# A change to a kernel

A Trainium2 kernel in Tile for eight cores. Each change is traced through the code before it is run; then its result is given, and at the end why.

## The inputs

From the reference program:

~~~python
D_MODEL = 1024
BATCH = 1
SEQ = 256
DEPTH = 1
D_MIX = D_MODEL
N_MIXERS = 4
GROUP_W = D_MIX // N_MIXERS
CONF_KERNEL = 31
CONF_GROUPS = 4
GN_EPS = 1e-5
SCONV_KERNEL = 3
ATT_HEADS = 4
HEAD_DIM = GROUP_W // ATT_HEADS
MOBA_BLOCK = 256
MOBA_TOP_K = 3
Q_BLOCK = 128
LRU_BLOCKS = 4
LRU_BLOCK_W = GROUP_W // LRU_BLOCKS
LRU_CONV = 4
LRU_C = 8.0
D_FF = 4 * D_MODEL
RMS_EPS = 1e-6
CONF_COLS = 2 * GROUP_W
SC_COLS = 3 * GROUP_W
ATT_COLS = 3 * GROUP_W
LRU_COLS = 2 * GROUP_W
IN_COLS = CONF_COLS + SC_COLS + ATT_COLS + LRU_COLS
kernel_name = "hybrid_parallel_groups_moba_rglru_conv"
_drawn_inputs = setup_float32
def setup_float32(seed: int = 0) -> dict:
    key = jax.random.key(0)
    ks = jax.random.split(key, 24)
    f32 = jnp.float32
    def nrm(k, shape, scale):
        return jax.random.normal(k, shape, f32) * scale
    def gain(k, shape):
        return 1.0 + 0.05 * jax.random.normal(k, shape, f32)
    u = jax.random.uniform(ks[20], (DEPTH, GROUP_W), f32, 0.9, 0.999)
    base = u ** (1.0 / LRU_C)
    lru_lam = jnp.log(base) - jnp.log1p(-base)
    return {
        "x": jax.random.normal(ks[0], (BATCH, SEQ, D_MODEL), f32),
        "pre_mix_g": gain(ks[1], (DEPTH, D_MODEL)),
        "w_in": nrm(ks[2], (DEPTH, D_MODEL, IN_COLS), D_MODEL ** -0.5),
        "conf_dw_w": nrm(ks[3], (DEPTH, CONF_KERNEL, GROUP_W), CONF_KERNEL ** -0.5),
        "conf_dw_b": nrm(ks[4], (DEPTH, GROUP_W), 0.02),
        "conf_gn_g": gain(ks[5], (DEPTH, GROUP_W)),
        "conf_gn_b": nrm(ks[6], (DEPTH, GROUP_W), 0.02),
        "sconv_w": nrm(ks[7], (DEPTH, SCONV_KERNEL, GROUP_W), SCONV_KERNEL ** -0.5),
        "lru_conv_w": nrm(ks[8], (DEPTH, LRU_CONV, GROUP_W), LRU_CONV ** -0.5),
        "lru_conv_b": nrm(ks[9], (DEPTH, GROUP_W), 0.02),
        "lru_wa": nrm(ks[10], (DEPTH, LRU_BLOCKS, LRU_BLOCK_W, LRU_BLOCK_W), LRU_BLOCK_W ** -0.5),
        "lru_ba": nrm(ks[11], (DEPTH, GROUP_W), 0.02),
        "lru_wx": nrm(ks[12], (DEPTH, LRU_BLOCKS, LRU_BLOCK_W, LRU_BLOCK_W), LRU_BLOCK_W ** -0.5),
        "lru_bx": nrm(ks[13], (DEPTH, GROUP_W), 0.02),
        "lru_lam": lru_lam,
        "w_out": nrm(ks[14], (DEPTH, D_MIX, D_MODEL), D_MIX ** -0.5),
        "post_mix_g": gain(ks[15], (DEPTH, D_MODEL)),
        "pre_mlp_g": gain(ks[16], (DEPTH, D_MODEL)),
        "mlp_w1": nrm(ks[17], (DEPTH, D_MODEL, D_FF), D_MODEL ** -0.5),
        "mlp_w2": nrm(ks[18], (DEPTH, D_FF, D_MODEL), D_FF ** -0.5),
        "post_mlp_g": gain(ks[19], (DEPTH, D_MODEL)),
    }
def setup_float32(seed=0):
    import zlib
    import numpy as np
    out = dict(_drawn_inputs(seed))
    spreads = {}
    factors = {'conf_dw_b': 3.614, 'conf_gn_b': 7.267, 'lru_ba': 59.076, 'lru_bx': 35.296}
    for name, (base, spread) in spreads.items():
        noise = np.random.default_rng([zlib.crc32(name.encode()), seed]).standard_normal(out[name].shape)
        drawn = base * np.exp(spread * noise) if base else spread * noise
        out[name] = __import__('jax').numpy.asarray(drawn.astype(out[name].dtype))
    for name, factor in factors.items():
        out[name] = (out[name] * factor).astype(out[name].dtype)
    return out
def setup_inputs():
    return {k: jnp.asarray(v).astype(jnp.bfloat16) for k, v in setup_float32(0).items()}
~~~

## The kernel

This version passes the check below.

~~~python
import concourse.bass as bass
from concourse import mybir
from concourse.libnrt import ArmIdentity, PhysicalAddress
from concourse.replica_groups import get_dma_mask_from_physical, logical_to_physical_core_id
E = mybir.EngineType
AF = mybir.ActivationFunctionType
OP = mybir.AluOpType
AX = mybir.AxisListType
BF = mybir.dt.bfloat16
F32 = mybir.dt.float32
GROUPS = [list(range(8))]
_RANK = [ArmIdentity(k, n=128).logical % 8 for k in range(128)]
ALIKE = [x for x in range(1, 128) if all(_RANK[k] == _RANK[k ^ x] for k in range(128))]
ARM_ENGINES = [E.PE, E.DVE, E.Activation, E.Pool, E.SP]
NEG = -1.0e30
LN1P = [.9999964239, -.4998741238, .3317990258, -.2407338084, .1676540711, -.0953293897, .0360884937, -.0064535442]
def input_shard_spec():
    a8 = ("core_a", "core_b", "hbm")
    g4 = ("core_a", "core_b")
    vec = (None, g4)
    return {
        "conf_dw_w": (None, None, g4), "conf_dw_b": vec, "conf_gn_g": vec, "conf_gn_b": vec,
        "sconv_w": (None, None, g4), "lru_conv_w": (None, None, g4), "lru_conv_b": vec,
        "lru_wa": (None, g4, None, None), "lru_ba": vec, "lru_wx": (None, g4, None, None),
        "lru_bx": vec, "lru_lam": vec,
        "mlp_w1": (None, None, a8), "mlp_w2": (None, a8, None),
    }
def kernel(tc, ins, outs):
    nc = tc.nc
    V, S, P, T, SY = nc.vector, nc.scalar, nc.gpsimd, nc.tensor, nc.sync
    x = ins["x"][0]
    w_in = ins["w_in"][0]
    with tc.sbuf_pool(name="sb", bufs=1) as sb, tc.psum_pool(name="ps", bufs=1) as pp:
        def st(name, shape, dt=BF):
            return sb.tile(shape, dt, name=name)
        bank = [pp.tile([128, 512], F32, name=f"bank{i}") for i in range(8)]
        def pbf(i):
            return bank[i][:].bitcast(BF)
        xt = st("xt", [128, 2, 1024])
        wt = st("wt", [128, 8, 320])
        wo = st("wo", [128, 8, 1024])
        w1 = st("w1", [128, 8, 512])
        w2 = st("w2", [128, 4, 1024])
        hT = st("hT", [128, 8, 256])
        sqj = st("sqj", [128, 1024])
        sqk = st("sqk", [128, 1024])
        ident = st("ident", [128, 128])
        ones = st("ones", [128, 256])
        tri = st("tri", [128, 128])
        rows = st("rows", [8, 128])
        gcol = st("gcol", [128, 8], F32)
        ss = st("ss", [128, 2], F32)
        mhalf = st("mhalf", [128, 2], F32)
        ss2 = st("ss2", [128, 2], F32)
        rst = st("rst", [128, 2], F32)
        diag = st("diag", [128, 2, 128])
        rbc = st("rbc", [128, 256], F32)
        y = st("y", [128, 256])
        yr = st("yr", [128, 8, 32])
        xres = st("xres", [128, 256])
        xg = st("xg", [128, 256])
        gpm = st("gpm", [128, 256], F32)
        gpl = st("gpl", [128, 256], F32)
        gpo = st("gpo", [128, 256], F32)
        gp2 = st("gp2", [128, 256], F32)
        gall = st("gall", [4, 3, 256])
        gsel = st("gsel", [4, 128])
        msel = st("msel", [128, 32], F32)
        bsel = st("bsel", [128, 128])
        rsel = st("rsel", [128, 2, 32])
        epsn = st("epsn", [128, 1], F32)
        crow = st("crow", [64, 64])
        crov = st("crov", [8, 64])
        crol = st("crol", [8, 64])
        vcol = st("vcol", [128, 16], F32)
        cbias = st("cbias", [128, 1])
        bcg = st("bcg", [128, 1], F32)
        bcol = st("bcol", [128, 1], F32)
        zf = st("zf", [128, 128], F32)
        cp = st("cp", [128, 128], F32)
        crs = st("crs", [8, 64])
        coef = st("coef", [64, 8], F32)
        rstb = st("rstb", [128, 2])
        grb = st("grb", [128, 2])
        lamc = st("lamc", [64, 1])
        ln_ = st("ln_", [64, 8], F32)
        ccol = st("ccol", [128, 64], F32)
        ctap = st("ctap", [128, 32])
        cmat = st("cmat", [128, 64])
        hsel = st("hsel", [128, 2])
        lconv = st("lconv", [128, 16, 64])
        sdiag = st("sdiag", [128, 3, 64])
        ua = st("ua", [128, 256])
        ub = st("ub", [128, 256])
        uc = st("uc", [128, 256])
        zb = st("zb", [128, 288])
        th = st("th", [128, 256])
        sq = st("sq", [128, 128])
        bc = st("bc", [128, 4], F32)
        gv = st("gv", [128, 2], F32)
        gr = st("gr", [128, 2], F32)
        f0 = st("f0", [128, 128], F32)
        f1 = st("f1", [128, 128], F32)
        f2 = st("f2", [128, 128], F32)
        f3 = st("f3", [128, 128], F32)
        f4 = st("f4", [128, 128], F32)
        f5 = st("f5", [128, 128], F32)
        h0 = st("h0", [128, 128], F32)
        hc = st("hc", [128, 1], F32)
        tr = st("tr", [128, 128])
        ti = st("ti", [128, 128])
        xc = st("xc", [128, 128])
        gs = st("gs", [128, 128])
        g1 = st("g1", [128, 128])
        g2 = st("g2", [128, 128])
        g3 = st("g3", [128, 128])
        gg = st("gg", [128, 128])
        wld = st("wld", [64, 2, 64])
        wab = st("wab", [128, 2, 128])
        qa = st("qa", [128, 256])
        ka = st("ka", [128, 256])
        pe_ = st("pexp", [128, 384])
        pt = st("ptT", [128, 384])
        vv = st("vv", [128, 2, 64])
        nm = st("nm", [128, 2], F32)
        sm = st("sm", [128, 2], F32)
        rsm = st("rsm", [128, 2], F32)
        est = st("est", [64, 4], F32)
        sp = st("sp", [128, 4], F32)
        rsl = st("rsl", [128, 2, 32])
        dmy = st("dmy", [128, 2], F32)
        def warm(n, w=256):
            for _ in range(n):
                T.matmul(bank[7][:, 0:w], lhsT=ones[:, 0:128], rhs=ones[:, 0:w], start=True, stop=True)
        with tc.manual_schedule(engines={E.PE, E.DVE, E.Activation, E.Pool, E.SP}):
            V.memset(dmy[:], 1.0)
            V.memset(crow[:], 0.0)
            V.memset(ones[:], 1.0)
            V.memset(crov[:], 0.0)
            V.memset(crol[:], 0.0)
            V.memset(crs[:], 0.0)
            for i in range(8):
                V.memset(coef[:, 4 * (i % 2) + i // 2:4 * (i % 2) + i // 2 + 1], 4.0 * LN1P[i])
            V.memset(epsn[:], 1e-6)
            V.memset(mhalf[:], -0.5)
            V.memset(zb[:], 0.0)
            SY.dma_start(out=xt[:, 0, :], in_=x[0:128, :])
            S.dma_start(out=xt[:, 1, :], in_=x[128:256, :])
            S.activation(dmy[:, 0:1], dmy[:, 0:1], AF.Exp)
            S.dma_start(out=rows[:], in_=ins["pre_mix_g"][0].rearrange("(k p) -> k p", p=128))
            S.dma_start(out=crow[0:31, :], in_=ins["conf_dw_w"][0])
            S.dma_start(out=crow[32:36, :], in_=ins["lru_conv_w"][0])
            pid = SY.partition_id()
            wk = w_in.rearrange("(k p) f -> p k f", p=128)
            wtv = wt[:].rearrange("p k (i f) -> p k i f", i=5)
            base = (pid // 2) * 64
            kd = pid % 2
            first = base + kd * 2048
            second = base + 768 + (1 - kd) * 512
            third = base + 512 + (1 - kd) * 1280
            for i, off in enumerate((first, first + 256, second, second + 256)):
                SY.dma_start(out=wtv[:, :, i], in_=wk[:, :, bass.ds(off, 64)])
            SY.dma_start(out=wld[:, 0, :], in_=ins["lru_wa"][0, 0])
            SY.dma_start(out=wld[:, 1, :], in_=ins["lru_wx"][0, 0])
            SY.dma_start(out=wtv[:, :, 4], in_=wk[:, :, bass.ds(third, 64)])
            P.affine_select(out=ident[:], in_=ones[:, 0:128], pattern=[[-1, 128]], compare_op=OP.is_equal,
                            fill=0.0, base=0, channel_multiplier=1)
            P.dma_start(out=lamc[:], in_=ins["lru_lam"][0].unsqueeze(1))
            P.dma_start(out=crs[0:3, :], in_=ins["sconv_w"][0])
            for i, (dst, nme) in enumerate([(crol, "lru_conv_b"), (crol, "lru_ba"), (crol, "lru_bx"),
                                            (crov, "conf_dw_b"), (crov, "conf_gn_g"), (crov, "conf_gn_b")]):
                P.dma_start(out=dst[i % 3:i % 3 + 1, :], in_=ins[nme][:, :])
            wov = ins["w_out"][0].rearrange("(i g c) d -> i c g d", i=4, g=4)
            wod = wo[:].rearrange("p (g s) d -> p s g d", s=2)
            small = []
            for i, nme in enumerate(["post_mix_g", "pre_mlp_g", "post_mlp_g"]):
                small.append((gall[:, i, :], ins[nme][0].rearrange("(j f) -> j f", j=4)))
            for g_ in range(0, 4, 2):
                for s_, m_, i_ in ((0, 0, 0), (0, 1, 2), (1, 0, 3), (1, 1, 1)):
                    SY.dma_start(out=wod[64 * m_:64 * m_ + 64, s_, g_:g_ + 2], in_=wov[i_, :, g_:g_ + 2])
                    if small:
                        dst, src = small.pop(0)
                        SY.dma_start(out=dst, in_=src)
            w1v = ins["mlp_w1"][0].rearrange("(k p) f -> p k f", p=128)
            w2v = ins["mlp_w2"][0].rearrange("(k p) f -> p k f", p=128)
            for j in range(4):
                V.tensor_copy(gsel[:, 32 * j:32 * j + 32], ident[0:4, j:j + 1].to_broadcast([4, 32]))
            warm(10)
            first_exchange = tc.collective(replica_groups=GROUPS, shared_outs=[yr[:]], sems=1)
            cc = first_exchange.__enter__()
            for aid in tc.SwitchCoreId([E.PE, E.DVE, E.Activation, E.Pool], n=128, alike=ALIKE):
                r = aid.logical % 8
                g, kind = r // 2, r % 2
                def vcols(src):
                    for hh in range(2):
                        T.transpose(pbf(6)[hh * 64:hh * 64 + 64, 512:520], src[:], ident[0:8, 0:8])
                def vcopy():
                    V.tensor_copy(vcol[:, 0:8], pbf(6)[:, 512:520])
                V.memset(rsl[:], 0.0)
                for t in range(2):
                    V.tensor_copy(rsl[:, t, 16 * t:16 * t + 16], ident[:, 16 * r:16 * r + 16])
                if kind == 0:
                    V.memset(cmat[:], -1.0 / 64)
                    V.memset(hsel[:], 0.0)
                    V.memset(cbias[:], 0.0)
                    V.memset(ctap[:], 0.0)
                    V.memset(hsel[0:64, 0:1], 1.0 / 64)
                    V.memset(hsel[64:128, 1:2], 1.0 / 64)
                    V.tensor_tensor(cmat[0:64, :], cmat[0:64, :], ident[0:64, 0:64], op=OP.add)
                    V.tensor_tensor(cmat[64:128, :], cmat[64:128, :], ident[64:128, 64:128], op=OP.add)
                else:
                    V.memset(wab[:], 0.0)
                    V.memset(zf[:], 0.0)
                for t in range(2):
                    V.scalar_tensor_tensor(sqk[:, 0:512], xt[:, t, 0:512], 1.0, xt[:, t, 0:512], op0=OP.mult, op1=OP.mult,
                                           accum_out=ss[:, t:t + 1])
                    S.activation(sqj[:, 0:512], xt[:, t, 512:1024], AF.Square, accum_out=ss2[:, t:t + 1])
                hb = [(0, k) for k in range(4)] + [(1, k) for k in range(3)] + [(4, 0)]
                for t in range(2):
                    for k in range(8):
                        if t == 1 and k == 0:
                            T.transpose(pbf(5)[:, 0:8], rows[:], ident[0:8, 0:8])
                        b, o = hb[k][0], hb[k][1] * 256
                        T.transpose(pbf(b)[:, o + t * 128:o + t * 128 + 128], xt[:, t, k * 128:(k + 1) * 128], ident[:])
                if kind == 1:
                    S.activation(ln_[:, 0:1], lamc[:], AF.Abs)
                    S.activation(ln_[:, 1:2], ln_[:, 0:1], AF.Exp, scale=-1.0)
                V.tensor_copy(gcol[:], pbf(5)[:, 0:8])
                V.tensor_tensor(ss[:], ss[:], ss2[:], op=OP.add)
                def dve_ht(k):
                    b, o = hb[k][0], hb[k][1] * 256
                    V.tensor_scalar(hT[:, k, :], pbf(b)[:, o:o + 256], gcol[:, k:k + 1], None, op0=OP.mult)
                dve_ht(0)
                V.tensor_scalar(rst[:], ss[:], 1.0 / 1024, 1e-6, op0=OP.mult, op1=OP.add)
                P.tensor_tensor(rstb[:], rst[:], mhalf[:], op=OP.pow)
                for k in (1, 2, 3, 7):
                    dve_ht(k)
                for k in (4, 5, 6):
                    S.activation(hT[:, k, :], pbf(1)[:, (k - 4) * 256:(k - 4) * 256 + 256], AF.Copy, scale=gcol[:, k:k + 1])
                if kind == 0:
                    P.memset(tri[:], 0.0)
                    P.affine_select(out=tri[:], in_=tri[:], pattern=[[-1, 128]], compare_op=OP.is_ge,
                                    fill=NEG, base=0, channel_multiplier=1)
                    P.memset(qa[64:65, :], 2.0 ** (-2.0 * (g + 1)))
                    P.iota(ka[64:65, :], pattern=[[1, 256]], base=0, channel_multiplier=0,
                           allow_small_or_imprecise_dtypes=True)
                else:
                    P.tensor_tensor(ln_[:, 2:3], ln_[:, 1:2], ln_[:, 1:2], op=OP.mult)
                    P.tensor_scalar(est[:, 0:4], coef[:, 4:8], ln_[:, 1:2], None, op0=OP.mult)
                    P.tensor_tensor(est[:, 0:4], est[:, 0:4], coef[:, 0:4], op=OP.add)
                    P.tensor_scalar(ln_[:, 3:4], lamc[:], -4.0, 0.0, op0=OP.mult, op1=OP.max)
                    for a_ in (2, 1, 0):
                        P.tensor_scalar(est[:, a_:a_ + 1], est[:, a_ + 1:a_ + 2], ln_[:, 2:3], est[:, a_:a_ + 1],
                                        op0=OP.mult, op1=OP.add)
                    for hh in range(2):
                        P.tensor_scalar(sp[hh * 64:hh * 64 + 64, 0:1], est[:, 0:1], ln_[:, 1:2], ln_[:, 3:4],
                                        op0=OP.mult, op1=OP.add)
                for hh in range(2):
                    T.transpose(pbf(6)[hh * 64:hh * 64 + 64, 0:64], crow[:], ident[0:64, 0:64])
                for j in range(4):
                    for t in range(2):
                        T.matmul(bank[7][32 * j:32 * j + 32, 256:512], lhsT=rsl[:, t, :],
                                 rhs=xt[:, t, 256 * j:256 * j + 256], start=t == 0, stop=t == 1,
                                 tile_position=(0, 32 * j))
                psA, psB = bank[2][:, 0:256], bank[3][:, 0:256]
                V.tensor_copy(ccol[:], pbf(6)[:, 0:64])
                for i, k in enumerate((0, 1, 4, 2, 3, 5, 7, 6)):
                    T.matmul(psA, lhsT=wt[:, k, 0:128], rhs=hT[:, k, :], start=i == 0, stop=i == 7)
                    if i == 4:
                        for t in range(2):
                            T.matmul(bank[5][:, t * 128:t * 128 + 128], lhsT=rstb[:, t:t + 1].to_broadcast([128, 128]),
                                     rhs=ident[:], start=True, stop=True)
                S.copy(rbc[:], bank[5][:, 0:256])
                S.copy(xres[:], bank[7][:, 256:512])
                vcols(crov if kind == 0 else crol)
                def gains(b):
                    for (bk, o), i, dst in zip(b, range(3), (gpm, gpl, gpo)):
                        T.matmul(bank[bk][:, o:o + 256], lhsT=gsel[:], rhs=gall[:, i, :], start=True, stop=True)
                    for (bk, o), i, dst in zip(b, range(3), (gpm, gpl, gpo)):
                        S.copy(dst[:], bank[bk][:, o:o + 256])
                if kind == 0:
                    V.tensor_scalar(ctap[0:64, 0:31], ccol[0:64, 0:31], 0.5, None, op0=OP.mult)
                    V.tensor_scalar(ctap[64:128, 0:30], ccol[64:128, 1:31], 0.5, None, op0=OP.mult)
                    tapv = ctap[:].rearrange("p (i two) -> p i two", two=2)
                    def taps(eng, a_, n_):
                        eng.tensor_tensor(lconv[:, a_:a_ + n_, :], cmat[:].unsqueeze(1).to_broadcast([128, n_, 64]),
                                          tapv[:, a_:a_ + n_, 0:1].to_broadcast([128, n_, 64]), op=OP.mult)
                    taps(P, 4, 6)
                    taps(P, 10, 6)
                    V.tensor_tensor(ua[:], psA, rbc[:], op=OP.mult)
                    taps(V, 0, 4)
                    S.activation(th[0:64, :], ua[64:128, :], AF.Tanh, scale=0.5)
                    for k in range(8):
                        T.matmul(psB, lhsT=wt[:, k, 128:256], rhs=hT[:, k, :], start=k == 0, stop=k == 7)
                    vcopy()
                    V.scalar_tensor_tensor(zb[0:64, 30:286], th[0:64, :], 1.0, ua[0:64, :], op0=OP.add, op1=OP.mult)
                    V.tensor_copy(zb[64:128, 29:285], zb[0:64, 30:286])
                    V.scalar_tensor_tensor(qa[0:64, :], psB[0:64, :], 0.125, rbc[0:64, :], op0=OP.mult, op1=OP.mult)
                    V.tensor_tensor(ka[0:64, :], psB[64:128, :], rbc[64:128, :], op=OP.mult)
                    V.tensor_copy(cbias[0:64, :], vcol[0:64, 0:1])
                    V.tensor_scalar(bc[:, 1:3], vcol[:, 1:3], 0.5, None, op0=OP.mult)
                    V.tensor_copy(rst[:], rstb[:])
                    psc = bank[0][:, 0:128]
                    s0, s1 = bank[1][:, 0:128], bank[2][:, 0:256]
                    for i in range(16):
                        for hh in range(2):
                            T.matmul(bank[0][hh * 64:hh * 64 + 64, 0:128], lhsT=lconv[:, i, :],
                                     rhs=zb[:, 2 * i + 128 * hh:2 * i + 128 * hh + 128], start=i == 0, stop=i == 15)
                        if i == 11:
                            for hh in range(2):
                                T.matmul(bank[5][hh * 64:hh * 64 + 64, 310:311], lhsT=cmat[:], rhs=cbias[:],
                                         start=True, stop=True)
                        if i == 10:
                            T.matmul(s0, lhsT=qa[0:65, 0:128], rhs=ka[0:65, 0:128], start=True, stop=False)
                            T.matmul(s0, lhsT=ident[:], rhs=tri[:], start=False, stop=True)
                            T.matmul(s1, lhsT=qa[0:65, 128:256], rhs=ka[0:65, :], start=True, stop=False)
                            T.matmul(bank[2][:, 128:256], lhsT=ident[:], rhs=tri[:], start=False, stop=True)
                    def values(t):
                        for k in range(8):
                            T.matmul(bank[4][:, t * 64:t * 64 + 64], lhsT=hT[:, k, t * 128:t * 128 + 128],
                                     rhs=wt[:, k, 256:320], start=k == 0, stop=k == 7)
                    values(0)
                    V.tensor_reduce(nm[:, 0:1], s0, axis=AX.X, op=OP.max, negate=True)
                    V.tensor_copy(bcol[:], bank[5][:, 310:311])
                    V.tensor_reduce(nm[:, 1:2], s1, axis=AX.X, op=OP.max, negate=True)
                    V.tensor_tensor(bcg[:], bcol[:], bc[:, 1:2], op=OP.mult)
                    S.activation(pe_[:, 0:128], s0, AF.Exp, bias=nm[:, 0:1], accum_out=sm[:, 0:1])
                    S.activation(sq[:], psc, AF.Square, bias=bcol[:])
                    S.activation(pe_[:, 128:384], s1, AF.Exp, bias=nm[:, 1:2], accum_out=sm[:, 1:2])
                    S.activation(f1[:], psc, AF.Identity, scale=bc[:, 1:2], bias=bcg[:])
                    V.reciprocal(rsm[:, 0:1], sm[:, 0:1])
                    V.tensor_scalar(diag[:, 0, :], ident[:], rsm[:, 0:1], None, op0=OP.mult)
                    T.matmul(bank[5][:, 300:302], lhsT=sq[:], rhs=hsel[:], start=True, stop=True)
                    values(1)
                    V.tensor_scalar(gv[:], bank[5][:, 300:302], 1e-5, None, op0=OP.add)
                    P.tensor_tensor(grb[:], gv[:], mhalf[:], op=OP.pow)
                    warm(1)
                    V.reciprocal(rsm[:, 1:2], sm[:, 1:2])
                    V.tensor_scalar(diag[:, 1, :], ident[:], rsm[:, 1:2], None, op0=OP.mult)
                    for t in range(3):
                        T.matmul(bank[2][:, t * 128:t * 128 + 128], lhsT=pe_[:, t * 128:t * 128 + 128],
                                 rhs=diag[:, (t + 1) // 2, :], start=True, stop=True)
                    for hh in range(2):
                        T.matmul(bank[5][hh * 64:hh * 64 + 64, 0:128], lhsT=grb[:, hh:hh + 1].to_broadcast([128, 64]),
                                 rhs=ident[:], start=True, stop=True)
                    for t in range(2):
                        V.tensor_scalar(vv[:, t, :], bank[4][:, t * 64:t * 64 + 64], rst[:, t:t + 1], None, op0=OP.mult)
                    V.tensor_tensor(f2[:], f1[:], bank[5][:, 0:128], op=OP.mult)
                    S.copy(pt[:], bank[2][:, 0:384])
                    V.tensor_scalar(f4[:], f2[:], bc[:, 2:3], None, op0=OP.add)
                    pso = bank[3][64:128, 0:256]
                    warm(2)
                    T.matmul(pso, lhsT=vv[:, 0, :], rhs=pt[:, 0:256], start=True, stop=False)
                    T.matmul(bank[3][64:128, 128:256], lhsT=vv[:, 1, :], rhs=pt[:, 256:384], start=False, stop=True)
                    S.activation(f3[:], f2[:], AF.Tanh, bias=bc[:, 2:3])
                    S.copy(y[64:128, :], pso)
                    for hh in range(2):
                        q = slice(hh * 64, hh * 64 + 64)
                        V.scalar_tensor_tensor(y[0:64, hh * 128:hh * 128 + 128], f3[q, :], 1.0, f4[q, :],
                                               op0=OP.add, op1=OP.mult)
                    V.tensor_copy(w1[0:64, 0, 0:1], ident[0:64, 0:1])
                    gains(((0, 0), (1, 0), (6, 0)))
                    S.activation(dmy[:, 1:2], dmy[:, 1:2], AF.Abs_reciprocal_sqrt)
                else:
                    for i in range(2):
                        V.tensor_scalar(lconv[0:64, i, :], ident[0:64, 0:64], ccol[0:64, 32 + 2 * i:33 + 2 * i],
                                        None, op0=OP.mult)
                        V.tensor_scalar(lconv[64:128, i, :], ident[64:128, 64:128], ccol[64:128, 33 + 2 * i:34 + 2 * i],
                                        None, op0=OP.mult)
                    vcopy()
                    V.tensor_tensor(zb[0:64, 3:259], psA[0:64, :], rbc[0:64, :], op=OP.mult)
                    T.transpose(pbf(5)[64:128, 600:608], crs[:], ident[0:8, 0:8])
                    V.tensor_copy(vcol[64:128, 8:16], pbf(5)[64:128, 600:608])
                    V.tensor_copy(zb[64:128, 2:258], zb[0:64, 3:259])
                    for i in range(2):
                        S.activation(sdiag[64:128, i, :], ident[64:128, 64:128], AF.Copy, scale=vcol[64:128, 8 + i:9 + i])
                    for k in range(4):
                        T.matmul(psB, lhsT=wt[:, k, 128:256], rhs=hT[:, k, :], start=k == 0, stop=k == 7)
                    for hh in range(2):
                        for i in range(2):
                            T.matmul(bank[6][hh * 64:hh * 64 + 64, 128:256], lhsT=lconv[:, i, :],
                                     rhs=zb[:, 2 * i + 128 * hh:2 * i + 128 * hh + 128], start=i == 0, stop=i == 1)
                    S.activation(xc[:], bank[6][:, 128:256], AF.Identity, bias=vcol[:, 0:1])
                    V.tensor_scalar(bc[:, 0:2], vcol[:, 1:3], 0.5, None, op0=OP.mult)
                    for hh in range(2):
                        q = slice(hh * 64, hh * 64 + 64)
                        V.tensor_copy(wab[q, :, q], wld[:])
                    for hh in range(2):
                        V.tensor_tensor(gs[hh * 64:hh * 64 + 64, :], psA[64:128, hh * 128:hh * 128 + 128],
                                        rbc[64:128, hh * 128:hh * 128 + 128], op=OP.mult)
                    for k in range(4, 8):
                        T.matmul(psB, lhsT=wt[:, k, 128:256], rhs=hT[:, k, :], start=k == 0, stop=k == 7)
                    T.matmul(bank[0][:, 0:128], lhsT=wab[:, 0, :], rhs=xc[:], start=True, stop=True)
                    T.matmul(bank[0][:, 128:256], lhsT=wab[:, 1, :], rhs=xc[:], start=True, stop=True)
                    S.activation(g1[:], gs[:], AF.Square)
                    S.activation(sdiag[64:128, 2, :], ident[64:128, 64:128], AF.Copy, scale=vcol[64:128, 10:11])
                    V.scalar_tensor_tensor(g2[:], g1[:], 1.0 / 0.044715, gs[:], op0=OP.add, op1=OP.mult)
                    S.activation(tr[:], bank[0][:, 0:128], AF.Tanh, scale=0.5, bias=bc[:, 0:1])
                    S.activation(ti[:], bank[0][:, 128:256], AF.Tanh, scale=0.5, bias=bc[:, 1:2])
                    S.activation(g3[:], g2[:], AF.Tanh, scale=0.7978845608028654 * 0.044715)
                    V.tensor_scalar(h0[:], tr[:], 1.0, sp[:, 0:1], op0=OP.add, op1=OP.mult)
                    S.activation(f0[:], h0[:], AF.Exp, scale=-1.0)
                    S.activation(f1[:], h0[:], AF.Tanh)
                    pss, ps3 = bank[1][64:128, 0:256], bank[4][64:128, 0:256]
                    for k in range(8):
                        T.matmul(ps3, lhsT=wt[:, k, 256:320], rhs=hT[:, k, :], start=k == 0, stop=k == 7)
                    P.tensor_tensor(f5[:], ti[:], xc[:], op=OP.mult)
                    P.tensor_tensor(f5[:], f5[:], xc[:], op=OP.add)
                    P.tensor_tensor(f2[:], f0[:], f0[:], op=OP.mult)
                    V.tensor_tensor(ub[64:128, :], psB[0:64, :], rbc[0:64, :], op=OP.mult)
                    V.tensor_tensor(uc[64:128, :], psB[64:128, :], rbc[64:128, :], op=OP.mult)
                    V.scalar_tensor_tensor(gg[:], g3[:], 1.0, gs[:], op0=OP.add, op1=OP.mult)
                    V.tensor_tensor(th[64:128, :], ub[64:128, :], uc[64:128, :], op=OP.mult)
                    V.tensor_tensor_scan(cp[64:128, :], f0[64:128, :], zf[64:128, :], 1.0, op0=OP.mult, op1=OP.add)
                    V.scalar_tensor_tensor(f3[:], f2[:], 1.0, f1[:], op0=OP.add, op1=OP.mult)
                    S.activation(f4[:], f3[:], AF.Sqrt, scale=0.0625)
                    P.tensor_tensor(cp[64:128, :], cp[64:128, :], gg[64:128, :], op=OP.mult)
                    warm(7)
                    T.matmul(pss, lhsT=sdiag[64:128, 2, :], rhs=th[64:128, :], start=True, stop=False)
                    T.matmul(bank[1][64:128, 1:256], lhsT=sdiag[64:128, 1, :], rhs=th[64:128, 0:255], start=False, stop=False)
                    T.matmul(bank[1][64:128, 2:256], lhsT=sdiag[64:128, 0, :], rhs=th[64:128, 0:254], start=False, stop=True)
                    V.tensor_tensor(ub[64:128, :], ps3, rbc[64:128, :], op=OP.mult)
                    S.copy(uc[64:128, :], pss)
                    P.tensor_tensor(y[64:128, :], uc[64:128, :], ub[64:128, :], op=OP.mult)
                    gains(((2, 0), (3, 0), (6, 0)))
                    S.activation(dmy[:, 1:2], dmy[:, 1:2], AF.Abs_reciprocal_sqrt)
                    warm(11)
                    V.tensor_tensor(f2[:], f4[:], f5[:], op=OP.mult)
                    V.tensor_tensor_scan(h0[:], f0[:], f2[:], 0.0, op0=OP.mult, op1=OP.add)
                    V.tensor_copy(hc[64:128, :], h0[0:64, 127:128])
                    V.tensor_tensor(f3[64:128, :], h0[64:128, :], gg[64:128, :], op=OP.mult)
                    V.tensor_tensor(y[0:64, 0:128], h0[0:64, :], gg[0:64, :], op=OP.mult)
                    V.scalar_tensor_tensor(y[0:64, 128:256], cp[64:128, :], hc[64:128, :], f3[64:128, :],
                                           op0=OP.mult, op1=OP.add)
                    V.tensor_copy(w1[0:64, 0, 0:1], ident[0:64, 0:1])
            for k in (0, 2, 4, 6, 1, 3, 5, 7):
                SY.dma_start(out=w1[:, k, :], in_=w1v[:, k, :])
            (s1_,) = cc.sems
            inc = cc.remote_dma_broadcast_einops(
                yr[:].rearrange("p r (t q) -> p r t q", t=2), y[:].rearrange("p (t s q) -> p t s q", t=2, s=8),
                remote_sem=s1_, rearrange="R p t S q -> S p R t q")
            cc.wait_inc(s1_, inc, acquire=[yr[:]])
            first_exchange.__exit__(None, None, None)
            V.tensor_tensor(gp2[:], gpm[:], gpl[:], op=OP.mult)
            V.tensor_reduce(msel[:], ident[:].rearrange("p (a q) -> p q a", q=32), axis=AX.X, op=OP.add)
            V.tensor_scalar(bsel[:].rearrange("p (a q) -> p a q", q=32), msel[:].unsqueeze(1).to_broadcast([128, 4, 32]),
                            1.0 / 1024, None, op0=OP.mult)
            V.tensor_tensor(xg[:], xres[:], gpl[:], op=OP.mult)
            psy = bank[0][:, 0:256]
            warm(8)
            for k in range(8):
                for j in range(4):
                    T.matmul(bank[0][32 * j:32 * j + 32, 0:256], lhsT=yr[:, k, :], rhs=wo[:, k, 256 * j:256 * j + 256],
                             start=k == 0, stop=k == 7, tile_position=(0, 32 * j))
            n1 = st("n1", [128, 4])
            n2 = st("n2", [128, 8], F32)
            junk = st("junk", [128, 256])
            junk2 = st("junk2", [128, 256])
            x2 = st("x2", [128, 256], F32)
            yg = st("yg", [128, 256], F32)
            yg2 = st("yg2", [128, 256], F32)
            h2 = st("h2", [128, 256])
            h2T = st("h2T", [128, 2, 128])
            ag = [st(f"ag{i}", [128, 8, n]) for i, n in enumerate((64, 64, 128))]
            rl = st("rl", [128, 4, 256])
            aT = st("aT", [128, 4, 256])
            part = st("part", [128, 2, 1024])
            red = [st(f"red{t}", [128, n]) for t, n in enumerate((1024, 512, 384, 128))]
            zg = st("zg", [128, 2, 256], F32)
            ov = st("ov", [128, 2, 256])
            oall = [st(f"oall{t}", [128, 1024]) for t in range(2)]
            with nc.allow_low_precision(reason="quarter sums in bf16"):
                S.activation(junk[:], psy, AF.Square, accum_out=n1[:, 0:1])
            V.tensor_tensor(yg2[:], psy, gp2[:], op=OP.mult)
            warm(2)
            T.matmul(bank[1][:, 0:1], lhsT=bsel[:], rhs=n1[:, 0:1], start=True, stop=True)
            warm(6)
            S.activation(n2[:, 0:1], bank[1][:, 0:1], AF.Abs_reciprocal_sqrt, bias=epsn[:])
            for c in range(2):
                q = slice(c * 128, c * 128 + 128)
                V.scalar_tensor_tensor(h2[:, q], yg2[:, q], n2[:, 0:1], xg[:, q], op0=OP.mult, op1=OP.add)
                T.transpose(pbf(3 - c)[:, 0:128], h2[:, q], ident[:])
            S.copy(h2T[:, 0, :], pbf(3)[:, 0:128])
            V.tensor_copy(h2T[:, 1, :], pbf(2)[:, 0:128])
            pieces = [(0, 0, 64), (0, 64, 64), (1, 0, 128)]
            with tc.collective(replica_groups=GROUPS, shared_outs=[a_[:] for a_ in ag], sems=3) as cc:
                incs = [cc.remote_dma_broadcast_einops(ag[i][:], h2T[:, c, o:o + n], remote_sem=cc.sems[i],
                                                       repeat="R p f -> S p R f") for i, (c, o, n) in enumerate(pieces)]
                for i in range(3):
                    cc.wait_inc(cc.sems[i], incs[i], acquire=[ag[i][:]])
            S.copy(w2[:, 0, 0:1], h2T[:, 1, 127:128])
            for k in range(4):
                SY.dma_start(out=w2[:, k, :], in_=w2v[:, k, :])
            V.memset(rsel[:], 0.0)
            with nc.allow_low_precision(reason="sums of a single one"):
                for t in range(2):
                    V.tensor_reduce(rsel[:, t, 16 * t:16 * t + 16], ident[:].rearrange("p (a q) -> p q a", q=16),
                                    axis=AX.X, op=OP.add)
            V.tensor_tensor(yg[:], psy, gpm[:], op=OP.mult)
            V.scalar_tensor_tensor(x2[:], yg[:], n2[:, 0:1], xres[:], op0=OP.mult, op1=OP.add)
            with nc.allow_low_precision(reason="quarter sums in bf16"):
                S.activation(junk2[:], x2[:], AF.Square, accum_out=n1[:, 1:2])
            warm(8)
            for i, (c, o, n) in enumerate(pieces):
                agv = ag[i][:].rearrange("p s (j t q) -> p j t s q", t=2, q=16)
                for m in range(4):
                    pm = bank[4 + m][:, 0:256] if m < 3 else bank[3][:, 0:256]
                    for jj in range(n // 32):
                        j = o // 32 + jj
                        T.matmul(pm, lhsT=w1[:, 2 * j + c, m * 128:m * 128 + 128], rhs=agv[:, jj],
                                 start=c == 0 and j == 0, stop=c == 1 and j == 3)
                    if c == 1:
                        S.activation(rl[:, m, :], pm, AF.Relu)
                        V.tensor_tensor(aT[:, m, :], rl[:, m, :], rl[:, m, :], op=OP.mult)
            T.matmul(bank[7][:, 300:301], lhsT=bsel[:], rhs=n1[:, 1:2], start=True, stop=True)
            V.tensor_scalar(n2[:, 1:2], bank[7][:, 300:301], 1e-6, None, op0=OP.add)
            V.scalar_tensor_tensor(n2[:, 2:3], n2[:, 1:2], 1e-6, n2[:, 1:2], op0=OP.mult, op1=OP.mult)
            def chain(t, pairs, b, bs):
                for (i, j, o, d, n) in pairs:
                    T.matmul(bank[b][32 * j:32 * j + 32, d:d + n], lhsT=rsel[:, t, :], rhs=red[i][:, o:o + n],
                             start=True, stop=True, tile_position=(0, 32 * j))
                psz = bank[b][:, 0:256]
                with nc.allow_low_precision(reason="quarter sums in bf16"):
                    S.activation(junk[:], psz, AF.Square, accum_out=n1[:, 2 + t:3 + t])
                V.tensor_tensor(zg[:, t, :], psz, gpo[:], op=OP.mult)
                T.matmul(bank[bs][:, 0:1], lhsT=bsel[:], rhs=n1[:, 2 + t:3 + t], start=True, stop=True)
                S.activation(n2[:, 4 + t:5 + t], bank[bs][:, 0:1], AF.Abs_reciprocal_sqrt, bias=n2[:, 2:3])
                V.scalar_tensor_tensor(ov[:, t, :], zg[:, t, :], n2[:, 4 + t:5 + t], x2[:], op0=OP.mult, op1=OP.add)
            outv = outs[0][0].rearrange("(t p) f -> t p f", t=2)
            def finish(cc, t):
                for arm in tc.SwitchCoreId([E.Pool, E.SP], n=128):
                    me = arm.logical % 8
                    home = arm.logical - me
                    node = arm.node_id_4
                    phys0 = logical_to_physical_core_id(home, node)
                    to = PhysicalAddress.from_phys(phys0, node_id=node)
                    for j in range(4):
                        cc.remote_dma(oall[t][16 * me:16 * me + 16, 256 * j:256 * j + 256],
                                      ov[32 * j + 16 * t:32 * j + 16 * t + 16, t, :],
                                      remote_sem=cc.sems[4 + t], pid=to.pnc, routing_id=to.rid,
                                      dma_engine_mask=get_dma_mask_from_physical(arm.pa.phys, phys0))
                    if me == 0:
                        total = 0
                        for o in range(8):
                            m_ = get_dma_mask_from_physical(logical_to_physical_core_id(home + o, node), phys0)
                            total += 4 * bin(m_).count("1")
                        cc.wait_inc(cc.sems[4 + t], total, acquire=[oall[t][:]])
                        SY.dma_start(out=outv[t], in_=oall[t][:])
            with tc.collective(replica_groups=GROUPS, shared_outs=[a_[:] for a_ in red] + [a_[:] for a_ in oall],
                               sems=6) as cc:
                incs = []
                def send(i, t, o, n):
                    incs.append(cc.remote_dma_broadcast_einops(red[i][:], part[:, t, o:o + n], remote_sem=cc.sems[i],
                                                               rearrange="R (S p) c -> S (R p) c"))
                for m in range(4):
                    for n_ in range(2):
                        T.matmul(bank[n_][:], lhsT=aT[:, m, 0:128], rhs=w2[:, m, n_ * 512:n_ * 512 + 512],
                                 start=m == 0, stop=m == 3)
                V.tensor_copy(part[:, 0, 0:512], bank[0][:])
                S.copy(part[:, 0, 512:1024], bank[1][:])
                send(0, 0, 0, 1024)
                for i, (o, n, b) in enumerate(((0, 512, 4), (512, 384, 5), (896, 128, 7))):
                    for m in range(4):
                        T.matmul(bank[b][:, 0:n], lhsT=aT[:, m, 128:256], rhs=w2[:, m, o:o + n],
                                 start=m == 0, stop=m == 3)
                    if i != 1:
                        V.tensor_copy(part[:, 1, o:o + n], bank[b][:, 0:n])
                    else:
                        S.copy(part[:, 1, o:o + n], bank[b][:, 0:n])
                    send(1 + i, 1, o, n)
                cc.wait_inc(cc.sems[0], incs[0], acquire=[red[0][:]])
                chain(0, [(0, j, 256 * j, 0, 256) for j in range(4)], 6, 2)
                finish(cc, 0)
                for i in (1, 2, 3):
                    cc.wait_inc(cc.sems[i], incs[i], acquire=[red[i][:]])
                chain(1, [(1, 0, 0, 0, 256), (1, 1, 256, 0, 256), (2, 2, 0, 0, 256), (2, 3, 256, 0, 128), (3, 3, 0, 128, 128)], 0, 3)
                finish(cc, 1)
~~~

## The check

Each version is built for the chip and then run in the instruction-level simulator with its race detector on. The run must end, and the outputs must be finite and agree with the reference within bounds. A version can fail by a data race, a semaphore race, a deadlock, NaN or inf, wrong values, a read of memory that it has not written, or a refusal by the build. The simulator fills memory that was never written with NaN and refuses most reads of bytes that still belong to an earlier tile. Tile gives a tile its slot at its first write; tiles of one tag take their slots in the order in which the code first writes them, while other ready work may be reordered; a deadlock over slots is found when the kernel is built. The race detector takes semaphore waits and drains, with what follows from them, as order. Queue order serves between TensorE's matmuls and transposes, except in the row-tile case below; on another engine it does not order a compute instruction's write after an earlier compute instruction's read, whatever the distance. It also counts as data races, when nothing orders them, two engines on one PSUM bank and 32-partition quadrant, reads included; two matmuls from different row tiles of one tiling mode into one bank and quadrant; and two Pool instructions in which different Q7 cores both read or both write the same 16 partitions, the cores being counted from each operand's start partition. A wait on an engine's compute instruction covers its earlier compute instructions. Most reads of SBUF or PSUM bytes last written under another tensor's name are refused, padding included.

## Change 1, to the kernel above

~~~diff
--- before.py
+++ after.py
@@ -67,7 +67,7 @@
         gsel = st("gsel", [4, 128])
         msel = st("msel", [128, 32], F32)
         bsel = st("bsel", [128, 128])
-        rsel = st("rsel", [128, 2, 32])
+        rsel = st("rsel", [128, 5, 32])
         epsn = st("epsn", [128, 1], F32)
         crow = st("crow", [64, 64])
         crov = st("crov", [8, 64])
@@ -452,7 +452,7 @@
                 for j in range(4):
                     T.matmul(bank[0][32 * j:32 * j + 32, 0:256], lhsT=yr[:, k, :], rhs=wo[:, k, 256 * j:256 * j + 256],
                              start=k == 0, stop=k == 7, tile_position=(0, 32 * j))
-            n1 = st("n1", [128, 4])
+            n1 = st("n1", [128, 8])
             n2 = st("n2", [128, 8], F32)
             junk = st("junk", [128, 256])
             junk2 = st("junk2", [128, 256])
@@ -466,9 +466,9 @@
             aT = st("aT", [128, 4, 256])
             part = st("part", [128, 2, 1024])
             red = [st(f"red{t}", [128, n]) for t, n in enumerate((1024, 512, 384, 128))]
-            zg = st("zg", [128, 2, 256], F32)
-            ov = st("ov", [128, 2, 256])
-            oall = [st(f"oall{t}", [128, 1024]) for t in range(2)]
+            zg = st("zg", [128, 3, 256], F32)
+            ov = st("ov", [128, 3, 256])
+            oall = [st(f"oall{t}", [n, 1024]) for t, n in enumerate((128, 64, 64))]
             with nc.allow_low_precision(reason="quarter sums in bf16"):
                 S.activation(junk[:], psy, AF.Square, accum_out=n1[:, 0:1])
             V.tensor_tensor(yg2[:], psy, gp2[:], op=OP.mult)
@@ -493,16 +493,17 @@
                 SY.dma_start(out=w2[:, k, :], in_=w2v[:, k, :])
             V.memset(rsel[:], 0.0)
             with nc.allow_low_precision(reason="sums of a single one"):
-                for t in range(2):
-                    V.tensor_reduce(rsel[:, t, 16 * t:16 * t + 16], ident[:].rearrange("p (a q) -> p q a", q=16),
-                                    axis=AX.X, op=OP.add)
+                V.tensor_reduce(rsel[:, 0, 0:16], ident[:].rearrange("p (a q) -> p q a", q=16), axis=AX.X, op=OP.add)
+            for b in range(2):
+                for hh in range(2):
+                    V.tensor_copy(rsel[:, 1 + 2 * b + hh, 16 + 8 * b:24 + 8 * b], rsel[:, 0, 8 * hh:8 * hh + 8])
             V.tensor_tensor(yg[:], psy, gpm[:], op=OP.mult)
             V.scalar_tensor_tensor(x2[:], yg[:], n2[:, 0:1], xres[:], op0=OP.mult, op1=OP.add)
             with nc.allow_low_precision(reason="quarter sums in bf16"):
                 S.activation(junk2[:], x2[:], AF.Square, accum_out=n1[:, 1:2])
             warm(8)
             for i, (c, o, n) in enumerate(pieces):
-                agv = ag[i][:].rearrange("p s (j t q) -> p j t s q", t=2, q=16)
+                agv = ag[i][:].rearrange("p s (j u q) -> p j u s q", u=4, q=8)
                 for m in range(4):
                     pm = bank[4 + m][:, 0:256] if m < 3 else bank[3][:, 0:256]
                     for jj in range(n // 32):
@@ -517,7 +518,8 @@
             V.scalar_tensor_tensor(n2[:, 2:3], n2[:, 1:2], 1e-6, n2[:, 1:2], op0=OP.mult, op1=OP.mult)
             def chain(t, pairs, b, bs):
                 for (i, j, o, d, n) in pairs:
-                    T.matmul(bank[b][32 * j:32 * j + 32, d:d + n], lhsT=rsel[:, t, :], rhs=red[i][:, o:o + n],
+                    sel = 0 if t == 0 else 2 * t - 1 + j // 2
+                    T.matmul(bank[b][32 * j:32 * j + 32, d:d + n], lhsT=rsel[:, sel, :], rhs=red[i][:, o:o + n],
                              start=True, stop=True, tile_position=(0, 32 * j))
                 psz = bank[b][:, 0:256]
                 with nc.allow_low_precision(reason="quarter sums in bf16"):
@@ -526,7 +528,9 @@
                 T.matmul(bank[bs][:, 0:1], lhsT=bsel[:], rhs=n1[:, 2 + t:3 + t], start=True, stop=True)
                 S.activation(n2[:, 4 + t:5 + t], bank[bs][:, 0:1], AF.Abs_reciprocal_sqrt, bias=n2[:, 2:3])
                 V.scalar_tensor_tensor(ov[:, t, :], zg[:, t, :], n2[:, 4 + t:5 + t], x2[:], op0=OP.mult, op1=OP.add)
-            outv = outs[0][0].rearrange("(t p) f -> t p f", t=2)
+            halves = outs[0][0].rearrange("(t p) f -> t p f", t=2)
+            late = halves[1].rearrange("(r b q) f -> b r q f", b=2, q=8)
+            first_row, n_rows = (0, 16, 24), (16, 8, 8)
             def finish(cc, t):
                 for arm in tc.SwitchCoreId([E.Pool, E.SP], n=128):
                     me = arm.logical % 8
@@ -535,8 +539,8 @@
                     phys0 = logical_to_physical_core_id(home, node)
                     to = PhysicalAddress.from_phys(phys0, node_id=node)
                     for j in range(4):
-                        cc.remote_dma(oall[t][16 * me:16 * me + 16, 256 * j:256 * j + 256],
-                                      ov[32 * j + 16 * t:32 * j + 16 * t + 16, t, :],
+                        a_, n = 32 * j + first_row[t], n_rows[t]
+                        cc.remote_dma(oall[t][n * me:n * me + n, 256 * j:256 * j + 256], ov[a_:a_ + n, t, :],
                                       remote_sem=cc.sems[4 + t], pid=to.pnc, routing_id=to.rid,
                                       dma_engine_mask=get_dma_mask_from_physical(arm.pa.phys, phys0))
                     if me == 0:
@@ -545,13 +549,16 @@
                             m_ = get_dma_mask_from_physical(logical_to_physical_core_id(home + o, node), phys0)
                             total += 4 * bin(m_).count("1")
                         cc.wait_inc(cc.sems[4 + t], total, acquire=[oall[t][:]])
-                        SY.dma_start(out=outv[t], in_=oall[t][:])
+                        if t == 0:
+                            SY.dma_start(out=halves[0], in_=oall[t][:])
+                        else:
+                            SY.dma_start(out=late[t - 1], in_=oall[t][:].rearrange("(r q) f -> r q f", q=8))
             with tc.collective(replica_groups=GROUPS, shared_outs=[a_[:] for a_ in red] + [a_[:] for a_ in oall],
-                               sems=6) as cc:
+                               sems=7) as cc:
                 incs = []
                 def send(i, t, o, n):
                     incs.append(cc.remote_dma_broadcast_einops(red[i][:], part[:, t, o:o + n], remote_sem=cc.sems[i],
-                                                               rearrange="R (S p) c -> S (R p) c"))
+                                                               rearrange="R (h S p) c -> S (R h p) c", sizes={"h": 2, "p": 8}))
                 for m in range(4):
                     for n_ in range(2):
                         T.matmul(bank[n_][:], lhsT=aT[:, m, 0:128], rhs=w2[:, m, n_ * 512:n_ * 512 + 512],
@@ -559,19 +566,28 @@
                 V.tensor_copy(part[:, 0, 0:512], bank[0][:])
                 S.copy(part[:, 0, 512:1024], bank[1][:])
                 send(0, 0, 0, 1024)
-                for i, (o, n, b) in enumerate(((0, 512, 4), (512, 384, 5), (896, 128, 7))):
+                for i, (b, c, o, n, bk) in enumerate(((0, 0, 0, 512, 4), (1, 0, 512, 384, 5), (1, 384, 896, 128, 7))):
                     for m in range(4):
-                        T.matmul(bank[b][:, 0:n], lhsT=aT[:, m, 128:256], rhs=w2[:, m, o:o + n],
-                                 start=m == 0, stop=m == 3)
+                        rows8 = aT[:, m, 128 + 64 * b:192 + 64 * b]
+                        for hh in range(2):
+                            T.matmul(bank[bk][64 * hh:64 * hh + 64, 0:n], lhsT=rows8,
+                                     rhs=w2[:, m, 512 * hh + c:512 * hh + c + n], start=m == 0, stop=m == 3,
+                                     tile_position=(0, 64 * hh))
                     if i != 1:
-                        V.tensor_copy(part[:, 1, o:o + n], bank[b][:, 0:n])
+                        V.tensor_copy(part[:, 1, o:o + n], bank[bk][:, 0:n])
                     else:
-                        S.copy(part[:, 1, o:o + n], bank[b][:, 0:n])
-                    send(1 + i, 1, o, n)
+                        S.copy(part[:, 1, o:o + n], bank[bk][:, 0:n])
+                    incs.append(cc.remote_dma_broadcast_einops(
+                        red[1 + i][:], part[:, 1, o:o + n], remote_sem=cc.sems[1 + i],
+                        rearrange="R (h S p) c -> S (R h p) c", sizes={"h": 2, "p": 8}))
                 cc.wait_inc(cc.sems[0], incs[0], acquire=[red[0][:]])
                 chain(0, [(0, j, 256 * j, 0, 256) for j in range(4)], 6, 2)
                 finish(cc, 0)
-                for i in (1, 2, 3):
+                cc.wait_inc(cc.sems[1], incs[1], acquire=[red[1][:]])
+                chain(1, [(1, j, 256 * (j % 2), 0, 256) for j in range(4)], 1, 4)
+                finish(cc, 1)
+                for i in (2, 3):
                     cc.wait_inc(cc.sems[i], incs[i], acquire=[red[i][:]])
-                chain(1, [(1, 0, 0, 0, 256), (1, 1, 256, 0, 256), (2, 2, 0, 0, 256), (2, 3, 256, 0, 128), (3, 3, 0, 128, 128)], 0, 3)
-                finish(cc, 1)
+                chain(2, [p_ for j in (0, 2) for p_ in ((2, j, 0, 0, 256), (2, j + 1, 256, 0, 128), (3, j + 1, 0, 128, 128))],
+                      0, 3)
+                finish(cc, 2)
~~~

### Trace

1. The hunks, in order.
- `rsel` grows from [128,2,32] to [128,5,32].
- `n1` grows to 8 columns.
- `zg` and `ov` get three slots. `oall` becomes tiles of 128, 64 and 64 rows.
- `rsel` is filled by one reduce and four copies.
- `agv` is split as u=4, q=8 instead of t=2, q=16.
- `chain` picks a selector `sel`.
- `halves`, `late`, `first_row` and `n_rows` replace `outv`. `finish` sends `n` rows, and the late stores use a split view of `oall[t]`.
- `sems` goes from 6 to 7, and the einops pattern gains `h`.
- Late W2 matmuls use 64-column tiles in banks 4, 5 and 7.
- Three chains run: banks 6/2, 1/4 and 0/3 for `b`/`bs`.

2. Token order. `h2T` has free index 32j + local row. The new view gives column u*64 + s*8 + q with local row 8u+q. All 4·8·8 = 256 columns are covered, and there are three free dims as before. For s=0: u=0,q=0 goes to column 0, and u=2,q=0 (row 16) to column 128. For s=7,u=3,q=7, row 31 goes to column 255. `aT[:, m, 0:128]` therefore still holds local rows 0 to 15, now ordered (u, s, q).

3. Do the first partials reach the right core? `part[:,0]` has partition 64h+8S+p, and the pattern is `R (h S p) c -> S (R h p) c` with h=2, p=8. Core S gets row 16R+8h+p of `red[0]`. `rsel[:, 0, 0:16]` is one where p%16 equals the column, so column 8h+p sums over R. That gives local rows 0 to 15, which agrees with `first_row[0]=0`, `n_rows[0]=16`.

4. Late partials, trip i=0: (b,c,o,n,bk) = (0,0,0,512,4). `rows8` is columns 128:192, which is u=2. Output partitions 0:64 take W2 columns 0:512, and 64:128 take 512:1024. Here h is the column half. Row 16R+8hh+p of `red[1]` is local row 16+p, half hh. Trip i=1 has `rows8` = 192:256 (u=3), W2 columns 512hh+0..383, and `part` columns 512:896, matching `red[2]` width 384. Trip i=2 has columns 512hh+384..511 and `part` 896:1024, matching `red[3]` width 128.

5. The selectors. `rsel[:, 1 + 2*b + hh, 16 + 8*b:24 + 8*b]` copies `rsel[:, 0, 8*hh:8*hh+8]`. For t=1, `sel` is 1,1,2,2 over j=0..3; for t=2 it is 3,3,4,4. In chain 1, j=3 reads `red[1]` columns 256:512 through selector 2, so half 1, features 768:1024. In chain 2, j=3 takes `red[2]` 256:384 into 0:128 and `red[3]` 0:128 into 128:256, hence features 768:896 and 896:1024. Results land at local rows 16..23 and 24..31, the values of `first_row`. All slots were zeroed by `V.memset(rsel[:], 0.0)`.

6. Rows a chain does not select: is their normalisation finite? Their sums are zero, and `n2[:, 2:3]` is 1e-6 times a positive square, so the reciprocal root is finite. `zg` is zero there and `ov` equals `x2`. `n1[:, 4]` and `n2[:, 6]` fit. Those rows are never sent.

7. PSUM flags. The two halves of a late product use disjoint quadrants of one bank, and each starts at m=0. The Trainium skill's PSUM page limits a `first_mm` clear to the bank and the quadrants written, so the interleaved hh groups do not disturb each other. `tile_position=(0, 64*hh)` matches output start 64hh, and K is 128, so there is no second row tile. In chain 2, quadrant j+1 receives two starts, but each group is one matmul with disjoint columns, so lost bits are harmless.

8. Bank reuse. Chain 1 writes bank 1, last read by `S.copy(part[:, 0, 512:1024], bank[1][:])`; its `bs` is bank 4, last read by the copy of `part[:, 1, 0:512]`. Chain 2 writes bank 0, read earlier by `V.tensor_copy(part[:, 0, 0:512], ...)`, and bank 3, read by a Relu. All of these are named tiles whose dependencies are tracked by bank. In a chain, the ScalarE Square and the VectorE product read one bank, and they belong to the same tracked tensor.

9. Semaphores. Sends use 0 to 3 and finishes use 4, 5 and 6, so seven suffice. `incs` is appended in the order 0,1,2,3. Each finish counts four transfers from eight cores by mask bits; does halving the rows to 8 change the count? The DMA page has SWDGE post from every engine whatever the shape, and `total` depends on the mask alone. The inside of `remote_dma` is not printed. Core 0 may wait in finish 0 or finish 1, but all of its partial sends were issued before the first chain, so no other core waits for something behind that wait.

10. Destinations. `oall[t][n*me:n*me+n]` for me=7, n=8 is 56:64 of 64 rows. The store goes to `late[t-1]`, row 16r+8b+q of the second half. Source row 8r+q is core r's local row 16+8b+q. The mapping is right, and both late stores touch disjoint rows.

11. The store's source is `oall[t][:].rearrange("(r q) f -> r q f", q=8)`, an SBUF view with a second dim stepping one partition. The Trainium skill's DMA page warns that a non-leading dim stepping partitions mis-addresses on the chip. Does it bite here? The dims are [8 rows, 8] and [1 row, 8], which collapse exactly to one partition dim of 64. If the builder collapses them the operand is ordinary; if it keeps them, the read leaves the 1024-element row or is refused. The printed lines do not show which. This stays open.

12. The einops source has partition 64h+8S+p, whose h and p dims cannot collapse for fixed S. The helper must cut it into separate transfers or express it otherwise. Its body is not printed; it does return the count that `wait_inc` uses, so splitting would be counted. This stays open too.

13. Space and precision. Growth per partition is 192 + 8 + 1024 + 512 + 2048 bytes, far below the free room. The one remaining bf16 reduce keeps its `allow_low_precision`, and the copies need none.

14. Weighing. Token order, selectors, banks, semaphore indices and counts all agree. The riskiest access is the split partition view of step 11, with step 12 behind it. A failure there would most likely be a refusal or a read outside the tile. For step 11 the line that speaks for it is `"(r q) f -> r q f"`, which keeps the 64 partitions in order and evenly spaced. No certain fault follows from the printed lines, so a pass is forecast by a narrow margin.

Verdict before the run: it passes the check (chance of passing: 56 in 100).

### Result

The version read memory that it had not written, or went out of bounds.

~~~text
concourse.bass_interp.WorkerFailure: Worker process crashed during simulation: 1 (exit code 1)
Worker 1 raised ValueError: oall1_1809: access pattern [[8192, 8], [1, 8192]] at element offset 0, with 2-byte elements, spans bytes [0, 16384) of each partition, counted from the tensor's first byte there, but the tensor's bytes there are [0, 2048). On trn2 a run past the end does not wrap into the next partition: it lands on whatever is allocated after the tensor in the same one. Keep the access inside the tensor, or allocate one tensor that covers the whole range
~~~

## Trying a fix

Step 11 found it. In the message, [8192, 8] is eight r groups, eight 1024-element rows apart, and [1, 8192] is q and f merged: 16384 bytes against 2048. The repair can keep q on dim 0; one store per r does, since each `late` block is [8, 1024].

~~~diff
--- before.py
+++ after.py
@@ -553,5 +553,6 @@
                             SY.dma_start(out=halves[0], in_=oall[t][:])
                         else:
-                            SY.dma_start(out=late[t - 1], in_=oall[t][:].rearrange("(r q) f -> r q f", q=8))
+                            for r_ in range(8):
+                                SY.dma_start(out=late[t - 1][r_], in_=oall[t][8 * r_:8 * r_ + 8, :])
             with tc.collective(replica_groups=GROUPS, shared_outs=[a_[:] for a_ in red] + [a_[:] for a_ in oall],
                                sems=7) as cc:
~~~

Each store now reads eight consecutive partitions of 1024 elements and writes eight consecutive output rows, so no pattern leaves its row. Eight stores per late tile cover all 64 rows once, and all follow the same acquire. No space is added. The remaining risk is the split source of the broadcasts in step 12, or a value or race fault that the crash hid; a pass is more likely than not. Chance of passing: 74 in 100.

The patched version passed the check.

The pass confirms that the split store was the fault and that nothing else fails the check, step 12's broadcasts included; the patched version was not run on a chip. The patch cures the fault: dim 0 alone now selects the partitions. It adds no order between engines and keeps the three parts of the output, the selectors and the sends. It gives up the single store per late tile, which becomes eight.

## Why change 1 failed

Only the leading dim of an SBUF operand selects partitions; a later step is applied inside that partition's row. The rule is in the message and in the Trainium skill's DMA page. Before the change, `SY.dma_start(out=outv[t], in_=oall[t][:])` moved 128 consecutive output rows and needed no split view.

A chip would be harmed too (not run): the DMA page measured such reads taking whatever bytes follow in the partition.

The trace in hindsight. Step 11 found the right line and the right warning and left the point open. It said that the dims `[8 rows, 8]` and `[1 row, 8]` "collapse exactly to one partition dim of 64", but it weighed only that merge against no merge. The inner pair fits as well, since `q` steps 1024 and `f` counts 1024. Without any merge, `q` is still a non-leading dim that steps a whole row, the case the DMA page warns of. Only one of three readings was legal, yet step 14 took the even spacing of the 64 partitions as support and forecast a pass.

The doubt in step 12 about `R (h S p) c -> S (R h p) c` concerns a pattern the patched version keeps, and the simulator accepted it there.

To carry over. When a change splits the row axis of an SBUF tile in a DMA operand, write out its steps in elements. If a later dim steps a whole row, or merges into a run longer than the row, expect the access to run along one partition, even when the split rows are consecutive.
